# A change to a kernel

A Trainium2 kernel in Tile. Each change is traced through the code before it is run; then its result is given, and at the end why.

## The inputs

From the reference program:

~~~python
D_MODEL = 1024
BATCH = 1
SEQ = 256
DEPTH = 2
ATT_HEADS = 8
ATT_HEAD_DIM = 64
ATT_WIDTH = ATT_HEADS * ATT_HEAD_DIM
POOL_GROUPS = 4
POOL_GROUP_DIM = 64
POOL_WIDTH = POOL_GROUPS * POOL_GROUP_DIM
POOL_WINDOWS = (2, 4, 8, 16)
HGRN_HEADS = 4
HGRN_KEY_DIM = 64
HGRN_VAL_DIM = 64
HGRN_WIDTH = HGRN_HEADS * HGRN_KEY_DIM
MIX_WIDTH = ATT_WIDTH + POOL_WIDTH + HGRN_HEADS * HGRN_VAL_DIM
DILATED_GROUPS = ((128, 1), (512, 4), (2048, 16))
NUM_BUCKETS = 32
MAX_DISTANCE = 1024
HGRN_CHUNK = 64
D_FF = 2816
IN_SPLITS = (ATT_WIDTH, ATT_WIDTH, ATT_WIDTH, POOL_WIDTH,
             HGRN_WIDTH, HGRN_HEADS * HGRN_VAL_DIM, HGRN_WIDTH, HGRN_WIDTH,
             HGRN_HEADS * HGRN_VAL_DIM)
IN_COLS = sum(IN_SPLITS)
EPS = 1e-6
NEG = -1e30
kernel_name = "hybrid_dilated_pool_hgrn2_encoder"
_drawn_inputs = setup_inputs
def setup_inputs(seed: int = 0) -> dict:
    key = jax.random.key(seed)
    ks = jax.random.split(key, 20)
    nrm = lambda k, shape, sc: jax.random.normal(k, shape, jnp.float32) * sc
    return {
        "x": nrm(ks[0], (BATCH, SEQ, D_MODEL), 1.0),
        "ffn1_norm": 1.0 + nrm(ks[1], (DEPTH, D_MODEL), 0.1),
        "ffn1_w_gate": nrm(ks[2], (DEPTH, D_MODEL, D_FF), D_MODEL ** -0.5),
        "ffn1_w_up": nrm(ks[3], (DEPTH, D_MODEL, D_FF), D_MODEL ** -0.5),
        "ffn1_w_down": nrm(ks[4], (DEPTH, D_FF, D_MODEL), D_FF ** -0.5),
        "mix_norm": 1.0 + nrm(ks[5], (DEPTH, D_MODEL), 0.1),
        "w_in": nrm(ks[6], (DEPTH, D_MODEL, IN_COLS), D_MODEL ** -0.5),
        "q_norm": 1.0 + nrm(ks[7], (DEPTH, ATT_HEADS, ATT_HEAD_DIM), 0.1),
        "k_norm": 1.0 + nrm(ks[8], (DEPTH, ATT_HEADS, ATT_HEAD_DIM), 0.1),
        "rel_bias": nrm(ks[9], (NUM_BUCKETS, ATT_HEADS), 0.5),
        "pool_w": nrm(ks[10], (DEPTH, POOL_GROUPS, POOL_GROUP_DIM, POOL_GROUP_DIM), POOL_GROUP_DIM ** -0.5),
        "pool_scale": 1.0 + nrm(ks[11], (DEPTH, POOL_WIDTH), 0.1),
        "hgrn_lb_logits": nrm(ks[12], (2, DEPTH, HGRN_WIDTH), 1.0),
        "hgrn_norm": 1.0 + nrm(ks[13], (DEPTH, HGRN_VAL_DIM), 0.1),
        "w_out": nrm(ks[14], (DEPTH, MIX_WIDTH, D_MODEL), MIX_WIDTH ** -0.5),
        "ffn2_norm": 1.0 + nrm(ks[15], (DEPTH, D_MODEL), 0.1),
        "ffn2_w_gate": nrm(ks[16], (DEPTH, D_MODEL, D_FF), D_MODEL ** -0.5),
        "ffn2_w_up": nrm(ks[17], (DEPTH, D_MODEL, D_FF), D_MODEL ** -0.5),
        "ffn2_w_down": nrm(ks[18], (DEPTH, D_FF, D_MODEL), D_FF ** -0.5),
    }
def setup_inputs(seed=0):
    import zlib
    import numpy as np
    out = dict(_drawn_inputs(seed))
    spreads = {}
    factors = {'q_norm': 4.349, 'k_norm': 4.621}
    for name, (base, spread) in spreads.items():
        noise = np.random.default_rng([zlib.crc32(name.encode()), seed]).standard_normal(out[name].shape)
        drawn = base * np.exp(spread * noise) if base else spread * noise
        out[name] = __import__('jax').numpy.asarray(drawn.astype(out[name].dtype))
    for name, factor in factors.items():
        out[name] = (out[name] * factor).astype(out[name].dtype)
    return out
~~~

## The kernel

This version passes the check below.

~~~python
from contextlib import ExitStack, nullcontext
import numpy as np
import concourse.bass as bass
import concourse.tile as tile
from concourse import mybir
F32 = mybir.dt.float32
F32R = mybir.dt.float32r
U8 = mybir.dt.uint8
AF = mybir.ActivationFunctionType
ALU = mybir.AluOpType
PSUM = bass.MemoryType.PSUM
DRAM = bass.MemoryType.DRAM
P = 128
D = 1024
T = 256
KC = D // P
DFF = 2816
NB = DFF // 256
DEPTH = 2
EPS = 1e-6
NEG = -1e30
LEVELS = (1, 2, 4, 8, 16)
C_GAIN = 0
C_QG = 48
C_KG = 56
C_PS = 64
C_HN = 68
C_LB = 70
C_PW = 78
N_PRM = C_PW + 512
K_ID = 0
K_BO = 128
N_CST = 256
HALF = 1024
IN_NAMES = ("hq", "q", "k", "zh", "hg", "v")
OUT_NAMES = ("pool", "a0", "rec", "a1")
WIDE = ("q", "k", "zh", "v")
IN_STEPS = [(nm, c) for nm in IN_NAMES for c in range(4 if nm in WIDE else 2)]
ORDER = (
    (
        "c:0 ga c:1 gb c:2 uv c:3 c:4 mm:0 c:5 put:0 mm:1 up:2 ns:q c:6 put:1 c:7 mm:2 up:4 c:8 put:2 nq:0 nq:1 c:9 mm:4 up:8 ns:k put:4 "
        "c:10 c:11 mm:8 up:16 put:8 c:12 nk:0 nk:1 c:13 sc:0 mm:16 up:32 put:16 c:14 sc:1 mm:32 up:64 put:32 band "
        "c:15 sc:2 tr:0 tr:1 mm:64 up:128 put:64 c:16 sc:3 tr:2 tr:3 mm:128 put:128 join c:17 tr:4 tr:5 pool c:18 rec rn1 tr:6 "
        "c:19 rn2 tr:7 o:pool pv:0 pv:1 o:a0 pv:2 pv:3 o:rec o:a1 "
    ),
    (
        "c:0 ga c:1 gb c:2 uv c:3 c:4 c:5 mm:0 ns:q put:0 c:6 mm:1 up:2 put:1 c:7 c:8 nq:0 nq:1 mm:2 up:4 put:2 c:9 ns:k mm:4 up:8 put:4 "
        "c:10 c:11 mm:8 up:16 put:8 c:12 nk:0 nk:1 c:13 mm:16 up:32 put:16 c:14 sc:0 mm:32 up:64 put:32 band "
        "c:15 sc:1 mm:64 up:128 put:64 tr:0 c:16 sc:2 tr:1 tr:2 mm:128 put:128 join c:17 sc:3 tr:3 tr:4 pool c:18 rec rn1 tr:5 "
        "c:19 rn2 tr:6 tr:7 o:pool pv:0 pv:1 o:a0 pv:2 pv:3 o:rec o:a1 "
    ),
)
LOOK = 4
FIRST = 400
T2 = 16
FFN_HALVES = 6 * NB
IN_HALVES = 24
OUT_HALVES = 8
N_HALVES = DEPTH * (2 * FFN_HALVES + IN_HALVES + OUT_HALVES)
class Trunk:
    def __init__(self, ctx, tc, x_in, wall, prm_in, rel_in, cst_in, cst2_in, msk_in, band_in, y_out):
        self.tc, self.nc = tc, tc.nc
        self.wall, self.y_out = wall, y_out
        nc = self.nc
        pool = lambda name, bufs=1, **k: ctx.enter_context(tc.tile_pool(name=name, bufs=bufs, **k))
        self.cp = pool("const")
        self.stg = pool("stage", 4)
        self.whl = pool("whl", LOOK + 1)
        self.xp = pool("xp")
        self.wk = pool("wk", 2)
        self.mx = pool("mx")
        self.pg = pool("pg", 4, space=PSUM)
        self.py = pool("py", 4, space=PSUM)
        self.dr = pool("dr", space=DRAM)
        self.stage_t, self.split_t = {}, {}
        self.n_dma = 0
        self.n_split = 0
        self.cur = 0
        self.pending = self.then = None
        self.look = LOOK
        self.x = self.cp.tile([P, 2, D], F32, name="x")
        self.prm = self.cp.tile([P, N_PRM], F32, name="prm")
        self.cst = self.cp.tile([P, N_CST], F32, name="cst")
        self.msk = self.cp.tile([P, 2 * len(LEVELS), 64], U8, name="msk")
        self.ones = self.cp.tile([P, P], F32, name="ones")
        self.bias = self.cp.tile([P, 2, 8, T], F32, name="bias")
        self.lbc = self.cp.tile([P, 3, 4], F32, name="lbc")
        self.band = self.cp.tile([P, 4, 2, T], F32, name="band")
        self.qgs = self.cp.tile([P, 8], F32, name="qgs")
        xr = x_in.rearrange("p (t d) -> p t d", t=2)
        self.ident = self.cst[:, K_ID:K_ID + P]
        nc.scalar.dma_start(self.ident, cst_in[:, K_ID:K_ID + P])
        nc.scalar.dma_start(self.prm[:, 0:C_PW], prm_in[:, 0:C_PW])
        w0 = self.stage_t[0] = self.stg.tile([P, HALF], F32, tag="stage", name="stage")
        self.n_dma = 1
        for dh in range(2):
            s = slice(dh * 512, dh * 512 + 512)
            for tt in range(2):
                nc.sync.dma_start(self.x[:, tt, s], xr[:, tt, s])
            if dh == 0:
                for j in range(2):
                    q = slice(j * HALF // 2, (j + 1) * HALF // 2)
                    nc.sync.dma_start(w0[:, q], wall[0][:, q])
        self.feed_dma(2)
        self.prm_in, self.cst_in = prm_in, cst_in
        self.bones = self.cp.tile([P, P], F32R, name="bones")
        cols = self.cp.tile([P, 4], F32, name="cols")
        self.eps, self.one = (cols[:, n:n + 1] for n in range(2))
        nc.vector.memset(self.eps, EPS)
        nc.vector.memset(self.one, 1.0)
        nc.vector.memset(self.ones, 1.0)
        self.rel_in, self.cst2_in, self.msk_in, self.band_in = rel_in, cst2_in, msk_in, band_in
    def feed_dma(self, upto):
        nc = self.nc
        while self.n_dma <= min(upto, N_HALVES - 1):
            t = self.stg.tile([P, HALF], F32, tag="stage", name="stage")
            nc.sync.dma_start(t, self.wall[self.n_dma])
            self.stage_t[self.n_dma] = t
            self.n_dma += 1
    def feed_split(self, upto):
        while self.n_split <= min(upto, N_HALVES - 1):
            self.split_part(self.n_split, 0, HALF)
            self.n_split += 1
    def split_part(self, i, c0, c1):
        nc = self.nc
        self.feed_dma(i)
        if c0 == 0:
            self.split_t[i] = (self.whl.tile([P, HALF], F32R, tag="hi", name="whi"),
                               self.whl.tile([P, HALF], F32R, tag="lo", name="wlo"))
        (hi, lo), st, s = self.split_t[i], self.stage_t[i], slice(c0, c1)
        nc.scalar.activation(hi[:, s], st[:, s], AF.Copy)
        nc.vector.tensor_tensor(lo[:, s], st[:, s], hi[:, s].bitcast(F32), op=ALU.subtract)
    def ahead(self, i):
        self.feed_dma(i + LOOK + 4)
        self.feed_split(i + self.look)
    def mm3(self, out, wh, wl, ah, al, start, stop):
        nc = self.nc
        nc.tensor.matmul(out, lhsT=wh, rhs=ah, start=start, stop=False, skip_group_check=True)
        nc.tensor.matmul(out, lhsT=wh, rhs=al, start=False, stop=False, skip_group_check=True)
        nc.tensor.matmul(out, lhsT=wl, rhs=ah, start=False, stop=stop, skip_group_check=True)
    def mm3t(self, out, ah, al, wh, wl, start, stop):
        nc = self.nc
        nc.tensor.matmul(out, lhsT=ah, rhs=wh, start=start, stop=False, skip_group_check=True)
        nc.tensor.matmul(out, lhsT=ah, rhs=wl, start=False, stop=False, skip_group_check=True)
        nc.tensor.matmul(out, lhsT=al, rhs=wh, start=False, stop=stop, skip_group_check=True)
    def half(self, i, n):
        hi, lo = self.split_t[i]
        v = lambda t: t.rearrange("p (k c) -> p k c", k=n)
        return v(hi), v(lo)
    def late_turn(self):
        if self.pending is not None:
            self.pending()
            self.pending = None
            self.look = min(self.look + 1, LOOK)
    def gate_up(self, i0, gu, mid=None):
        for q in range(4):
            if q == 1:
                self.late_turn()
            if q == 2 and mid is not None:
                mid()
            if q == 3 and self.then is not None:
                self.then()
                self.then, self.look = None, LOOK
            self.ahead(i0 + q)
            wh, wl = self.half(i0 + q, 2)
            for tt in range(2):
                s = slice(tt * P, tt * P + P)
                for kk in range(2):
                    k = 2 * q + kk
                    self.mm3t(gu[tt], self.xh[:, k, s], self.xl[:, k, s], wh[:, kk, :], wl[:, kk, :],
                              start=(k == 0), stop=(k == KC - 1))
    def proj_pair(self, i0, accs, mid=None):
        self.ahead(i0)
        ws = [self.half(i0 + n, KC) for n in range(4)]
        order = [(kc, n) for kc in range(4) for n in range(4)] + [(kc, n) for n in range(4) for kc in range(4, KC)]
        for kc, n in order:
            if (kc, n) == (2, 0):
                self.late_turn()
            if (kc, n) == (KC - 1, 1) and mid is not None:
                mid()
            wh, wl = ws[n]
            self.mm3(accs[n // 2][:, n % 2, :], wh[:, kc, :], wl[:, kc, :], self.xh[:, kc, :], self.xl[:, kc, :],
                     start=(kc == 0 and n % 2 == 0), stop=(kc == KC - 1 and n % 2 == 1))
    def proj_half(self, i, acc, c):
        self.ahead(i)
        wh, wl = self.half(i, KC)
        for kc in range(KC):
            self.mm3(acc[:, c, :], wh[:, kc, :], wl[:, kc, :], self.xh[:, kc, :], self.xl[:, kc, :],
                     start=(kc == 0 and c == 0), stop=(kc == KC - 1 and c == 1))
    def wide_half(self, i, accs, c):
        self.ahead(i)
        wh, wl = self.half(i, 2)
        for tt in range(2):
            s = slice(tt * P, tt * P + P)
            for kk in range(2):
                k = 2 * c + kk
                self.mm3t(accs[tt], self.xh[:, k, s], self.xl[:, k, s], wh[:, kk, :], wl[:, kk, :],
                          start=(k == 0), stop=(k == KC - 1))
    def down(self, i, ys, ah, al, first, last, mid=None, post=None):
        for dh in range(2):
            self.ahead(i + dh)
            wh, wl = self.half(i + dh, 2)
            for tt in range(2):
                s = slice(tt * P, tt * P + P)
                for f in range(2):
                    self.mm3t(ys[2 * dh + tt], ah[:, f, s], al[:, f, s], wh[:, f, :], wl[:, f, :],
                              start=(first and f == 0), stop=(last and f == 1))
                if post is not None:
                    post(dh, tt)
            if dh == 0 and mid is not None:
                mid()
    def t2(self, name, dt=F32):
        return self.wk.tile([P, 2, T], dt, tag="t2", name=name, bufs=T2)
    def split(self, src):
        hi, lo = self.t2("hi", F32R), self.t2("lo", F32R)
        self.nc.scalar.activation(hi, src, AF.Copy)
        self.nc.vector.tensor_tensor(lo, src, hi.bitcast(F32), op=ALU.subtract)
        return hi, lo
    def new_xt(self):
        self.xh = self.xp.tile([P, KC, T], F32R, tag="xh", name="xh")
        self.xl = self.xp.tile([P, KC, T], F32R, tag="xl", name="xl")
        self.ss = self.wk.tile([P, 64], F32, tag="ss", name="ss", bufs=2)[:, 0:4]
        self.xps = {}
    def parts(self, stage, k, src):
        nc = self.nc
        g = self.prm[:, C_GAIN + stage * 8 + k:C_GAIN + stage * 8 + k + 1]
        nc.scalar.activation(self.xh[:, k, :], src, AF.Copy, scale=g)
        nc.vector.scalar_tensor_tensor(self.xl[:, k, :], src, g, self.xh[:, k, :].bitcast(F32),
                                       op0=ALU.mult, op1=ALU.subtract)
    def squares(self, stage, dh, tt):
        nc = self.nc
        sq = self.t2("sq").rearrange("p a t -> p (a t)")
        n = 2 * dh + tt
        nc.scalar.activation(sq, self.x[:, tt, dh * 512:dh * 512 + 512], AF.Square, accum_out=self.ss[:, n:n + 1])
        if n == 3 and stage % 3 != 2:
            self.tables = self.tc.keep_in_program_order(
                nc.scalar.preload_act_table_set("natural_log_exp_and_others"))
    def turn(self, stage, dh, tt):
        nc = self.nc
        for j in range(4):
            k = 4 * dh + j
            if tt == 0 and j % 2 == 0:
                self.xps[k // 2] = self.pg.tile([P, 2, T], F32, tag="g", name="xps")
            nc.tensor.transpose(self.xps[k // 2][:, j % 2, tt * P:tt * P + P], self.x[:, tt, k * P:k * P + P], self.ident)
        if tt == 1:
            for k in range(4 * dh, 4 * dh + 4):
                self.parts(stage, k, self.xps[k // 2][:, k % 2, :])
    def rms(self, rows=False):
        nc = self.nc
        rc = self.rc = self.wk.tile([P, 2], F32, tag="rc", name="rc", bufs=2)
        nc.vector.tensor_tensor(rc, self.ss[:, 0:2], self.ss[:, 2:4], op=ALU.add)
        with self.tc.issue_after(self.tables.ins):
            nc.scalar.activation(rc, rc, AF.Ln, scale=1.0 / D, bias=self.eps)
        nc.scalar.activation(rc, rc, AF.Exp, scale=-0.5)
        if rows:
            dg = self.wk.tile([P, 2, P], F32, tag="dg", name="dg", bufs=1)
            for tt in range(2):
                nc.vector.tensor_scalar(dg[:, tt, :], self.ident, rc[:, tt:tt + 1], None, op0=ALU.mult)
            ps = self.pg.tile([P, 512], F32, tag="g", name="rps")
            nc.tensor.matmul(ps[:, 0:T], lhsT=self.ones, rhs=dg.rearrange("p a t -> p (a t)"), start=True, stop=True)
            self.r = self.wk.tile([P, T], F32, tag="r", name="r", bufs=1)
            nc.scalar.activation(self.r, ps[:, 0:T], AF.Copy)
    def rb(self):
        return self.r[:, None, :].to_broadcast([P, 2, T])
    def ffn(self, stage, post):
        nc = self.nc
        i0 = self.cur
        seq = []
        for b in range(NB):
            seq += [("g", b), ("g+", b)]
            if b:
                seq.append(("d", b - 1))
        seq.append(("d", NB - 1))
        idx = {s: i0 + 2 * n for n, s in enumerate(seq)}
        hs = {}
        ys = None
        for b in range(NB):
            if b == 3 and stage == 0:
                self.setup_loads(silu)
            if b == 6 and stage == 0:
                self.setup()
            gu = [self.pg.tile([P, 512], F32, tag="g", name="gu") for _ in range(2)]
            self.gate_up(idx["g", b], gu, mid=turn if b == 1 else None)
            if b == 0:
                self.rms()
            g2 = self.t2("g2")
            h = self.t2("h")
            for tt in range(2):
                r = self.rc[:, tt:tt + 1]
                silu = nc.scalar.activation(g2[:, tt, :], gu[tt][:, 0:256], AF.Silu, scale=r)
                nc.vector.scalar_tensor_tensor(h[:, tt, :], gu[tt][:, 256:512], r, g2[:, tt, :], op0=ALU.mult, op1=ALU.mult)
            def turn(h=h, b=b):
                hp = self.pg.tile([P, 2, T], F32, tag="g", name="hp")
                for f in range(2):
                    for tt in range(2):
                        nc.tensor.transpose(hp[:, f, tt * P:tt * P + P], h[:, tt, f * P:f * P + P], self.ident)
                hs[b] = self.split(hp)
            if b == 0:
                ys = [self.py.tile([P, 512], F32, tag="y", name="ya") for _ in range(4)]
            else:
                self.down(idx["d", b - 1], ys, *hs[b - 1], first=(b == 1), last=False, mid=turn)
        nxt = self.xt_hook(stage)
        nxt()
        self.down(idx["d", NB - 1], ys, *hs[NB - 1], first=False, last=True,
                  post=lambda dh, tt: self.add(ys[2 * dh + tt], 0.5, dh, tt, post))
        self.cur = i0 + FFN_HALVES
    def xt_hook(self, stage):
        return self.new_xt if stage < 5 else (lambda: None)
    def add(self, y, by, dh, tt, post):
        s = self.x[:, tt, dh * 512:dh * 512 + 512]
        self.nc.vector.scalar_tensor_tensor(s, y, by, s, op0=ALU.mult, op1=ALU.add)
        post(dh, tt)
    def to_stage(self, stage):
        def post(dh, tt):
            self.squares(stage, dh, tt)
            self.late_turn()
            self.pending = lambda: self.turn(stage, dh, tt)
        return post
    def out_part(self, dh, tt):
        yr = self.y_out.rearrange("p (t d) -> p t d", t=2)
        s = slice(dh * 512, dh * 512 + 512)
        self.nc.sync.dma_start(yr[:, tt, s], self.x[:, tt, s])
    def setup_loads(self, after):
        nc = self.nc
        cst2 = self.mx.tile([32, 1024], F32, tag="dw", name="cst2", bufs=2)
        rel = self.mx.tile([32, 8], F32, tag="rel", name="rel")
        mskf = self.mx.tile([P, 2 * len(LEVELS), 64], F32, tag="Kp", name="mskf")
        with self.tc.issue_after(after.ins):
            nc.scalar.dma_start(cst2, self.cst2_in)
            nc.scalar.dma_start(rel, self.rel_in)
            nc.scalar.dma_start(self.cst[:, K_BO:], self.cst_in[:, K_BO:])
            nc.scalar.dma_start(self.prm[:, C_PW:], self.prm_in[:, C_PW:])
            nc.scalar.dma_start(mskf, self.msk_in.rearrange("p (l c) -> p l c", c=64))
            nc.scalar.dma_start(self.band, self.band_in.rearrange("p (g s t) -> p g s t", g=4, s=2))
        self.later = cst2, rel, mskf
    def setup(self):
        nc = self.nc
        cst2, rel, mskf = self.later
        nc.vector.tensor_copy(self.msk, mskf)
        nc.vector.tensor_copy(self.bones, self.cst[:, K_BO:K_BO + P])
        ps = self.pg.tile([P, 512], F32, tag="g", name="bps")
        nc.tensor.matmul(ps[0:8, :], lhsT=rel, rhs=cst2[:, 0:512], start=True, stop=True)
        brow = self.mx.tile([8, 512], F32, tag="dw", name="brow", bufs=2)
        nc.vector.scalar_tensor_tensor(brow, ps[0:8, :], -1.0, cst2[0:8, 512:1024], op0=ALU.mult, op1=ALU.subtract)
        dr = self.dr.tile([8, 512], F32, name="drow")
        nc.gpsimd.dma_start(dr, brow)
        skew = self.dr.tile([P, 8, 512], F32, name="skew")
        a, b = dr[:, :], skew[:, :, :]
        nc.gpsimd.dma_start(skew, bass.AP(tensor=a.tensor, offset=a.offset, ap=[[0, P], [512, 8], [1, 512]]))
        for qt in range(2):
            src = bass.AP(tensor=b.tensor, offset=b.offset + 255 - 128 * qt, ap=[[8 * 512 - 1, P], [512, 8], [1, 256]])
            nc.gpsimd.dma_start(self.bias[:, qt], src)
        nc.vector.scalar_tensor_tensor(self.qgs, self.prm[:, C_QG:C_QG + 8], -0.125, self.prm[:, C_KG:C_KG + 8],
                                       op0=ALU.mult, op1=ALU.mult)
    def lower_bounds(self):
        nc = self.nc
        l0 = self.prm[:, C_LB:C_LB + 4]
        l1 = self.prm[:, C_LB + 4:C_LB + 8]
        tl = lambda n: self.mx.tile([P, 4], F32, tag="lb" + n, name="lb" + n)
        m, e0, e1, s, lb, z = (tl(n) for n in ("m", "e0", "e1", "s", "lb", "z"))
        nc.vector.tensor_tensor(m, l0, l1, op=ALU.max)
        nc.vector.tensor_tensor(e0, l0, m, op=ALU.subtract)
        nc.vector.tensor_tensor(e1, l1, m, op=ALU.subtract)
        with self.tc.issue_after(self.tables.ins):
            nc.scalar.activation(e0, e0, AF.Exp)
            nc.scalar.activation(e1, e1, AF.Exp)
        nc.vector.tensor_tensor(s, e0, e1, op=ALU.add)
        nc.vector.reciprocal(s, s)
        nc.vector.tensor_tensor(e0, e0, s, op=ALU.mult)
        nc.vector.tensor_tensor(e1, e1, s, op=ALU.mult)
        nc.vector.tensor_tensor(lb, e0, e1, op=ALU.add)
        nc.vector.tensor_tensor(lb, lb, e0, op=ALU.subtract)
        nc.vector.tensor_scalar(e1, lb, -1.0, 1.0, op0=ALU.mult, op1=ALU.add)
        nc.vector.tensor_copy(self.lbc[:, 0, :], lb)
        nc.vector.tensor_copy(self.lbc[:, 2, :], e1)
        nc.vector.tensor_scalar(z, e1, 0.0, NEG, op0=ALU.is_le, op1=ALU.mult)
        nc.vector.tensor_scalar(e1, e1, 2.0 ** -40, None, op0=ALU.max)
        nc.scalar.activation(e1, e1, AF.Ln)
        nc.vector.tensor_tensor(self.lbc[:, 1, :], e1, z, op=ALU.add)
    def mixer(self, l):
        nc = self.nc
        mx, pg, py = self.mx, self.pg, self.py
        i0 = self.cur
        o0 = i0 + IN_HALVES
        V = {}
        def tl(tag, shape, dt=F32, **k):
            return mx.tile(shape, dt, tag=tag, name=tag, **k)
        def bank(name):
            return pg.tile([P, 2, T], F32, tag="g", name=name)
        def gates_evac(ga, gb):
            fl = V["fl"] = tl("dw", [P, 4, T], bufs=2)
            nc.vector.tensor_tensor(fl[:, 0:2, :], ga, self.rb(), op=ALU.mult)
            nc.vector.tensor_tensor(fl[:, 2:4, :], gb, self.rb(), op=ALU.mult)
        def gates_a():
            fl = V["fl"]
            ta = V["ta"] = tl("dw", [P, 4, T], bufs=2)
            nc.scalar.activation(ta, fl, AF.Abs)
            nc.scalar.activation(ta, ta, AF.Exp, scale=-1.0)
            nc.scalar.activation(ta, ta, AF.Ln, bias=self.one)
            nc.vector.scalar_tensor_tensor(ta, fl, 0.0, ta, op0=ALU.min, op1=ALU.subtract)
        def gates_b():
            fl, ls = V["fl"], V["ta"]
            k = V["k"] = tl("k", [P, 4, T])
            nc.vector.tensor_tensor(k, ls, fl, op=ALU.subtract)
            f = tl("dw", [P, 4, T], bufs=2)
            nc.scalar.activation(f, ls, AF.Exp)
            if l == 0:
                nc.scalar.activation(k, k, AF.Exp)
            else:
                for h in range(4):
                    nc.scalar.activation(k[:, h, :], k[:, h, :], AF.Exp, bias=self.lbc[:, 1, h:h + 1])
                    nc.vector.tensor_scalar(f[:, h, :], f[:, h, :], self.lbc[:, 2, h:h + 1], self.lbc[:, 0, h:h + 1],
                                            op0=ALU.mult, op1=ALU.add)
            V["tot", 1] = f.rearrange("p h t -> p (h t)")
        def hq_evac(acc):
            q = V["q"] = tl("q", [P, 4, T])
            r = self.r[0:64, None, 0:T].to_broadcast([64, 2, T])
            r2 = self.r[64:128, None, 0:T].to_broadcast([64, 2, T])
            nc.vector.tensor_tensor(q[0:64, 0:4:2, :], acc[0:64], r, op=ALU.mult)
            nc.vector.tensor_tensor(q[64:128, 1:4:2, :], acc[64:128], r2, op=ALU.mult)
            nc.scalar.activation(q[64:128, 0:4:2, :], q[0:64, 0:4:2, :], AF.Copy)
            nc.scalar.activation(q[0:64, 1:4:2, :], q[64:128, 1:4:2, :], AF.Copy)
        def lev_init():
            q, k, f = V["q"], V["k"], V["tot", 1].rearrange("p (h t) -> p h t", h=4)
            U = V["U"] = tl("U", [P, 4, T])
            W = V["W"] = tl("W", [P, 4, T])
            a, b = slice(0, 64), slice(64, 128)
            nc.scalar.activation(W[a], k[a], AF.Copy)
            nc.scalar.activation(U[b], k[b], AF.Copy)
            nc.vector.tensor_tensor(U[a], q[a], f[a], op=ALU.mult)
            nc.vector.tensor_tensor(W[b], q[b], f[b], op=ALU.mult)
            V["tots"] = tl("dw", [P, 4 * T], bufs=2)
        def lev_up(m):
            n = 2 * T // m
            o = 4 * T - 4 * n
            old = V["tot", m // 2].rearrange("p (n c) -> p n c", c=2)
            for nm, c in (("U", 1), ("W", 0)):
                t = V[nm].rearrange("p h t -> p (h t)").rearrange("p (n c) -> p n c", c=m)[:, :, c * m // 2:(c + 1) * m // 2]
                nc.vector.tensor_tensor(t, t, old[:, :, 1 - c:2 - c].to_broadcast([P, 4 * T // m, m // 2]), op=ALU.mult)
            if m < 128:
                new = V["tot", m] = V["tots"][:, o:o + 2 * n]
                nc.vector.tensor_tensor(new[:, :, None], old[:, :, 0:1], old[:, :, 1:2], op=ALU.mult)
        def lev_mm(m):
            if m == 0:
                ps = V["ps", m] = [py.tile([P, 512], F32, tag="y", name="lev")]
            else:
                ps = V["ps", m] = [py.tile([P, 512], F32, tag="y", name="lev") for _ in range(2)]
                U, W = V["U"], V["W"]
                dirs = ((slice(0, 64), W, U), (slice(64, 128), U, W))
            for hb in range(8):
                h, b = divmod(hb, 2)
                if m < 64:
                    for d in range(1 if m == 0 else 2):
                        for e in range(2):
                            s = slice(b * P + e * 64, b * P + e * 64 + 64)
                            a, c = (V["k"][:, h, s], V["q"][:, h, s]) if m == 0 else \
                                (dirs[d][1][dirs[d][0], h, s], dirs[d][2][dirs[d][0], h, s])
                            nc.tensor.matmul(ps[d][e * 64:e * 64 + 64, hb * 64:hb * 64 + 64], lhsT=a, rhs=c,
                                             start=(hb == 0), stop=(hb == 7), skip_group_check=True)
                    continue
                for d in range(2):
                    p, K, Q = dirs[d]
                    if m == 64:
                        s, t = (slice(b * P + e * 64, b * P + e * 64 + 64) for e in (d, 1 - d))
                        nc.tensor.matmul(ps[d][p, hb * 64:hb * 64 + 64], lhsT=K[p, h, s], rhs=Q[p, h, t],
                                         start=(hb == 0), stop=(hb == 7), skip_group_check=True)
                    elif b == 0:
                        s, t = (slice(e * P, e * P + P) for e in (d, 1 - d))
                        nc.tensor.matmul(ps[d][:, h * P:h * P + P], lhsT=K[p, h, s], rhs=Q[p, h, t],
                                         start=(h == 0), stop=(h == 3), skip_group_check=True)
        def lev_put(m):
            ps = V["ps", m]
            f = lambda t: t.rearrange("p a b -> p (a b)")
            v = lambda t: t.rearrange("p (a b) -> p a b", b=64)
            if m == 0:
                V["A"] = tl("A", [P, 8, 64])
                nc.scalar.activation(f(V["A"]), ps[0], AF.Copy)
            elif m < 32:
                for d in range(2):
                    n = 2 * LEVELS.index(m) + d
                    nc.vector.copy_predicated(V["A"], self.msk[:, n, None, :].to_broadcast([P, 8, 64]), v(ps[d]))
            elif m == 32:
                for d in range(2):
                    for e in range(2):
                        p, c = slice(e * 64 + d * 32, e * 64 + d * 32 + 32), slice((1 - d) * 32, (1 - d) * 32 + 32)
                        nc.scalar.activation(V["A"][p, :, c], v(ps[d])[p, :, c], AF.Copy)
            elif m == 64:
                V["Ad"] = tl("Ad", [P, 8, P])
                for d in range(2):
                    p, c = slice(d * 64, d * 64 + 64), slice((1 - d) * 64, (1 - d) * 64 + 64)
                    nc.scalar.activation(V["Ad"][p, :, c], v(ps[d])[p], AF.Copy)
            else:
                V["Ao"] = tl("Kp", [P, 8, P])
                for d in range(2):
                    nc.scalar.activation(f(V["Ao"][:, 4 * d:4 * d + 4]), ps[d], AF.Copy)
        def lev_join():
            for e in range(2):
                p = slice(e * 64, e * 64 + 64)
                nc.vector.tensor_copy(V["Ad"][p, :, p], V["A"][p])
        def rec_mm():
            ops = V["ops"] = bank("ops")
            vh = V["vh"]
            for hp in range(2):
                for e in range(2):
                    h = 2 * hp + e
                    for tb in range(2):
                        for n, sb in enumerate((tb, 1 - tb)):
                            A = V["Ad"][:, 2 * h + tb, :] if sb == tb else V["Ao"][:, 4 * sb + h, :]
                            nc.tensor.matmul(ops[e * 64:e * 64 + 64, hp, tb * P:tb * P + P],
                                             lhsT=vh[:, sb, h * 64:h * 64 + 64], rhs=A,
                                             start=(hp == 0 and tb == 0 and n == 0),
                                             stop=(hp == 1 and tb == 1 and n == 1), skip_group_check=True)
        def head_rs(sq, tag):
            ps = pg.tile([P, 512], F32, tag="g", name="hss")
            f = lambda t: t.rearrange("p a t -> p (a t)")
            hi, lo = sq
            nc.tensor.matmul(ps, lhsT=self.bones, rhs=f(hi), start=True, stop=False)
            nc.tensor.matmul(ps, lhsT=self.bones, rhs=f(lo), start=False, stop=True)
            rs = self.t2(tag)
            rf = rs.rearrange("p a t -> p (a t)")
            nc.scalar.activation(rf, ps, AF.Ln, scale=1.0 / 64, bias=self.eps)
            nc.scalar.activation(rf, rf, AF.Exp, scale=-0.5)
            return rs
        def rec_squares():
            sq = self.t2("sq")
            nc.scalar.activation(sq, V["ops"], AF.Square)
            V["osq"] = self.split(sq)
        def rec_norm():
            ops = V["ops"]
            rs = head_rs(V["osq"], "rrs")
            nc.vector.tensor_tensor(rs, rs, ops, op=ALU.mult)
            nc.vector.scalar_tensor_tensor(rs, rs, self.prm[:, C_HN + l:C_HN + l + 1], V["hg"],
                                           op0=ALU.mult, op1=ALU.mult)
            V["yrec"] = self.split(rs)
        def hg_evac(acc):
            hg = V["hg"] = tl("hg", [P, 2, T])
            t = self.t2("hgt")
            nc.vector.tensor_tensor(hg, acc, self.rb(), op=ALU.mult)
            nc.scalar.activation(t, hg, AF.Abs)
            nc.scalar.activation(t, t, AF.Exp, scale=-1.0)
            nc.scalar.activation(t, t, AF.Ln, bias=self.one)
            nc.vector.scalar_tensor_tensor(t, hg, 0.0, t, op0=ALU.min, op1=ALU.subtract)
            nc.scalar.activation(t, t, AF.Exp)
            nc.vector.tensor_tensor(hg, hg, t, op=ALU.mult)
        def qk_evac(which, accs):
            ss = V["ss" + which] = tl("hs", [P, 2, 8], bufs=2)
            for tt in range(2):
                z = V["z" + which, tt] = self.t2("z" + which).rearrange("p a t -> p (a t)")
                nc.scalar.activation(z, accs[tt], AF.Copy, scale=self.rc[:, tt:tt + 1])
                sq = self.t2("sq").rearrange("p a t -> p (a t)")
                nc.scalar.activation(sq, z, AF.Square)
                nc.vector.tensor_reduce(ss[:, tt, :], sq.rearrange("p (h c) -> p h c", c=64), axis=mybir.AxisListType.X, op=ALU.add)
            nc.scalar.activation(ss, ss, AF.Ln, scale=1.0 / 64, bias=self.eps)
            nc.scalar.activation(ss, ss, AF.Exp, scale=-0.5)
        def qk_scale(which):
            for tt in range(2):
                z = V["z" + which, tt].rearrange("p (h c) -> p h c", c=64)
                nc.vector.tensor_tensor(z, z, V["ss" + which][:, tt, :, None].to_broadcast([P, 8, 64]), op=ALU.mult)
        def qk_turn(which, j):
            H, L = (V[nm + which] if j else V.setdefault(nm + which, tl(nm + which, [P, 4, T], F32R)) for nm in "HL")
            tp = bank("tp")
            for n in range(2):
                for tt in range(2):
                    c = (2 * j + n) * P
                    nc.tensor.transpose(tp[:, n, tt * P:tt * P + P], V["z" + which, tt][:, c:c + P], self.ident)
            s = slice(2 * j, 2 * j + 2)
            if which == "k":
                nc.scalar.activation(H[:, s, :], tp, AF.Copy)
                nc.vector.tensor_tensor(L[:, s, :], tp, H[:, s, :].bitcast(F32), op=ALU.subtract)
                return
            for n in range(2):
                i = 2 * j + n
                g = self.qgs[:, 4 * l + i:4 * l + i + 1]
                nc.scalar.activation(H[:, i, :], tp[:, n, :], AF.Copy, scale=g)
                nc.vector.scalar_tensor_tensor(L[:, i, :], tp[:, n, :], g, H[:, i, :].bitcast(F32),
                                               op0=ALU.mult, op1=ALU.subtract)
        def tok_evac(dst, accs):
            for tt in range(2):
                nc.scalar.activation(dst[:, tt, :], accs[tt], AF.Copy, scale=self.rc[:, tt:tt + 1])
        def att_scores(hp):
            sc = [bank("sc") for _ in range(2)]
            for qt in range(2):
                s = slice(qt * P, qt * P + P)
                for n, (a, b) in enumerate(("HH", "HL", "LH")):
                    for e in range(2):
                        p = slice(e * 64, e * 64 + 64)
                        nc.tensor.matmul(sc[e][:, qt, :], lhsT=V[a + "q"][p, hp, s], rhs=V[b + "k"][p, hp, :],
                                         start=(qt == 0 and n == 0), stop=(qt == 1 and n == 2), skip_group_check=True)
            for e in range(2):
                softmax(2 * hp + e, sc[e])
        def softmax(h, sc):
            pt = V["P", h] = self.t2("P")
            st = tl("st", [P, 8], bufs=3)
            for qt in range(2):
                nc.vector.tensor_tensor_reduce(pt[:, qt, :], sc[:, qt, :], self.bias[:, qt, h, :], scale=1.0,
                                               scalar=3.0e38, op0=ALU.add, op1=ALU.min, accum_out=st[:, qt:qt + 1])
            for qt in range(2):
                nc.scalar.activation(pt[:, qt, :], pt[:, qt, :], AF.Exp, scale=-1.0, bias=st[:, qt:qt + 1],
                                     accum_out=st[:, 4 + qt:5 + qt])
            nc.vector.reciprocal(st[:, 6:8], st[:, 4:6])
            for qt in range(2):
                nc.vector.tensor_scalar(pt[:, qt, :], pt[:, qt, :], st[:, 6 + qt:7 + qt], None, op0=ALU.mult)
        def att_tr(h):
            pt = V["P", h]
            tp = py.tile([P, 2, T], F32, tag="y", name="tp")
            for kt in range(2):
                for qt in range(2):
                    nc.tensor.transpose(tp[:, kt, qt * P:qt * P + P], pt[:, qt, kt * P:kt * P + P], self.ident)
            pT = V["PT", h] = self.t2("PT")
            nc.scalar.activation(pT, tp, AF.Copy)
        def att_pv(hp):
            va = V["va"]
            if hp % 2 == 0:
                V["pv"] = bank("pv")
            pv = V["pv"]
            for kt in range(2):
                for e in range(2):
                    h = 2 * hp + e
                    nc.tensor.matmul(pv[e * 64:e * 64 + 64, hp % 2, :], lhsT=va[:, kt, h * 64:h * 64 + 64],
                                     rhs=V["PT", h][:, kt, :], start=(kt == 0 and hp % 2 == 0),
                                     stop=(kt == 1 and hp % 2 == 1), skip_group_check=True)
            if hp % 2 == 1:
                V["yatt", hp // 2] = self.split(pv)
        def pool_band():
            ps = bank("pbs")
            for j in range(2):
                for st in range(2):
                    for e in range(2):
                        g = 2 * j + e
                        nc.tensor.matmul(ps[e * 64:e * 64 + 64, j, :], lhsT=V["uh"][:, st, g * 64:g * 64 + 64],
                                         rhs=self.band[:, g, st, :], start=(j == 0 and st == 0), stop=(j == 1 and st == 1),
                                         skip_group_check=True)
            pm = V["pm"] = tl("pm", [P, 2, T])
            nc.scalar.activation(pm, ps, AF.Copy)
        def pool_out():
            ps = bank("pps")
            for n in range(2):
                c = C_PW + (2 * l + n) * P
                nc.tensor.matmul(ps[:, n, :], lhsT=self.prm[:, c:c + P], rhs=V["pm"][:, n, :], start=(n == 0),
                                 stop=(n == 1), skip_group_check=True)
            yh, yl = V["ypool"] = self.t2("yh", F32R), self.t2("yl", F32R)
            for n in range(2):
                sc = self.prm[:, C_PS + 2 * l + n:C_PS + 2 * l + n + 1]
                nc.scalar.activation(yh[:, n, :], ps[:, n, :], AF.Copy, scale=sc)
                nc.vector.scalar_tensor_tensor(yl[:, n, :], ps[:, n, :], sc, yh[:, n, :].bitcast(F32),
                                               op0=ALU.mult, op1=ALU.subtract)
        ga, gb = bank("ga"), bank("gb")
        self.proj_pair(i0, (ga, gb), mid=lambda: self.rms(rows=True))
        gates_evac(ga, gb)
        if l == 0:
            self.lower_bounds()
        V["va"] = tl("va", [P, 2, 512])
        V["uh"] = tl("uh", [P, 2, 512])
        V["vh"] = V["uh"][:, :, T:]
        ev = {
            "hq": hq_evac, "hg": hg_evac,
            "q": lambda a: qk_evac("q", a), "k": lambda a: qk_evac("k", a), "v": lambda a: tok_evac(V["va"], a),
            "zh": lambda a: tok_evac(V["uh"], a),
        }
        acc = {}
        def take(n):
            nm, c = IN_STEPS[n]
            wide = nm in WIDE
            if c == 0:
                acc[nm] = [pg.tile([P, 512], F32, tag="g", name=nm) for _ in range(2)] if wide else bank(nm)
            (self.wide_half if wide else self.proj_half)(i0 + 4 + n, acc[nm], c)
            if c == (3 if wide else 1):
                ev[nm](acc[nm])
        ys = []
        def out(nm):
            n = OUT_NAMES.index(nm)
            if n == 0:
                ys.extend(py.tile([P, 512], F32, tag="y", name="wo") for _ in range(4))
            src = V["yatt", int(nm[1])] if nm[0] == "a" else V["y" + nm]
            last = n == len(OUT_NAMES) - 1
            if last:
                self.new_xt()
            post = lambda dh, tt: self.add(ys[2 * dh + tt], 1.0, dh, tt, self.to_stage(3 * l + 2))
            self.down(o0 + 2 * n, ys, *src, first=n == 0, last=last, post=post if last else None)
        do = {
            "c": take, "ga": gates_a, "gb": gates_b, "uv": lev_init, "up": lev_up, "mm": lev_mm,
            "put": lev_put, "join": lev_join, "band": pool_band, "pool": pool_out, "ns": qk_scale, "nq": lambda j: qk_turn("q", j),
            "nk": lambda j: qk_turn("k", j), "sc": att_scores, "tr": att_tr, "pv": att_pv, "rec": rec_mm,
            "rn1": rec_squares, "rn2": rec_norm, "o": out,
        }
        for step in ORDER[l].split():
            nm, _, arg = step.partition(":")
            with self.tc.high_priority(offset=FIRST) if nm in ("ga", "gb", "uv", "up") else nullcontext():
                do[nm](*([int(arg) if arg.isdigit() else arg] if arg else []))
        self.cur = o0 + OUT_HALVES
    def body(self):
        nc = self.nc
        self.new_xt()
        idle = self.pg.tile([P, 512], F32, tag="g", name="idle")
        for _ in range(12):
            self.nc.tensor.matmul(idle[:, 0:P], lhsT=self.ones, rhs=self.ones, start=True, stop=True)
        for j in range(2):
            self.split_part(0, j * HALF // 2, (j + 1) * HALF // 2)
        self.n_split = 1
        for tt in range(2):
            self.turn(0, 0, tt)
        self.feed_dma(5)
        def second():
            for tt in range(2):
                self.turn(0, 1, tt)
        def sums():
            for dh in range(2):
                for tt in range(2):
                    self.squares(0, dh, tt)
        self.pending, self.then, self.look = second, sums, 0
        for l in range(DEPTH):
            self.ffn(3 * l, self.to_stage(3 * l + 1))
            self.mixer(l)
            self.ffn(3 * l + 2, self.to_stage(3 * l + 3) if l + 1 < DEPTH else self.out_part)
def trunk_kernel(tc, *aps):
    with ExitStack() as ctx:
        ctx.enter_context(tc.manual_schedule(engines={mybir.EngineType.SP, mybir.EngineType.PE}))
        Trunk(ctx, tc, *aps).body()
def _cols(w):
    n = w.shape[1] // P
    return w.reshape(KC, P, n, P).transpose(2, 1, 0, 3).reshape(n, P, HALF)
def _wides(w):
    return w.reshape(4, 2, P, 512).transpose(0, 2, 1, 3).reshape(4, P, HALF)
def _pairs(g, u):
    v = lambda w: w.reshape(4, 2, P, NB, 256).transpose(3, 0, 2, 1, 4)
    return np.concatenate([v(g), v(u)], axis=-1).reshape(4 * NB, P, HALF)
def _rows(w):
    n = w.shape[0] // 256
    return w.reshape(n, 2, P, 2, 512).transpose(0, 3, 2, 1, 4).reshape(2 * n, P, HALF)
def _in_order():
    a = np.arange
    part = lambda o: a(o, o + 256)
    ff, fb = part(2304), part(2560)
    gates = np.concatenate([np.concatenate([ff[64 * h:64 * h + 64], fb[64 * h:64 * h + 64]]) for h in range(4)])
    cols = dict(q=a(0, 512), k=a(512, 1024), v=a(1024, 1536), zh=np.concatenate([part(1536), part(2048)]), hq=part(1792), hg=part(2816))
    return [("gates", gates)] + [(n, cols[n]) for n in IN_NAMES]
def _out_order():
    a = np.arange
    rows = dict(a0=a(0, 256), a1=a(256, 512), pool=a(512, 768), rec=a(768, 1024))
    return np.concatenate([rows[n] for n in OUT_NAMES])
def _pack(inp):
    wall = np.empty((N_HALVES, P, HALF), np.float32)
    n = 0
    def put(a):
        nonlocal n
        wall[n:n + len(a)] = a
        n += len(a)
    for l in range(DEPTH):
        for part in ("ffn1", "mix", "ffn2"):
            if part == "mix":
                for nm, cols in _in_order():
                    put((_wides if nm in WIDE else _cols)(inp["w_in"][l][:, cols]))
                put(_rows(inp["w_out"][l][_out_order()]))
                continue
            gu = _pairs(inp[part + "_w_gate"][l], inp[part + "_w_up"][l])
            d = _rows(inp[part + "_w_down"][l])
            for b in range(NB):
                put(gu[4 * b:4 * b + 4])
                if b:
                    put(d[2 * b - 2:2 * b])
            put(d[2 * NB - 2:])
    prm = np.zeros((P, N_PRM), np.float32)
    for l in range(DEPTH):
        for s, nm in enumerate(("ffn1_norm", "mix_norm", "ffn2_norm")):
            c = C_GAIN + (3 * l + s) * 8
            prm[:, c:c + 8] = inp[nm][l].reshape(8, P).T
        prm[:, C_QG + 4 * l:C_QG + 4 * l + 4] = inp["q_norm"][l].reshape(4, P).T
        prm[:, C_KG + 4 * l:C_KG + 4 * l + 4] = inp["k_norm"][l].reshape(4, P).T
        prm[:, C_PS + 2 * l:C_PS + 2 * l + 2] = inp["pool_scale"][l].reshape(2, P).T
        prm[0:64, C_HN + l] = inp["hgrn_norm"][l]
        prm[64:128, C_HN + l] = inp["hgrn_norm"][l]
        for h in range(4):
            prm[0:64, C_LB + 4 * l + h] = inp["hgrn_lb_logits"][0, l, 64 * h:64 * h + 64]
            prm[64:128, C_LB + 4 * l + h] = inp["hgrn_lb_logits"][1, l, 64 * h:64 * h + 64]
        for n_ in range(2):
            c = C_PW + (2 * l + n_) * P
            prm[0:64, c:c + 64] = inp["pool_w"][l, 2 * n_]
            prm[64:128, c + 64:c + 128] = inp["pool_w"][l, 2 * n_ + 1]
    x = np.ascontiguousarray(inp["x"][0].reshape(2, P, D).transpose(1, 0, 2).reshape(P, 2 * D))
    return x, wall, prm
def _constants():
    cst = np.zeros((P, N_CST), np.float32)
    cst[:, K_ID:K_ID + P] = np.eye(P)
    cst[0:64, K_BO:K_BO + 64] = 1.0
    cst[64:128, K_BO + 64:K_BO + 128] = 1.0
    t, s = np.arange(T)[None, :], np.arange(T)[:, None]
    band = np.zeros((P, 4, 2, T), np.float32)
    for g, win in enumerate((2, 4, 8, 16)):
        lo, hi = np.clip(t - win // 2, 0, T), np.clip(t + win - win // 2, 0, T)
        w = ((s >= lo) & (s < hi)) / (hi - lo) - (s == t)
        band[:, g] = w.astype(np.float32).reshape(2, P, T).transpose(1, 0, 2)
    rel = np.arange(511) - 255
    n = np.abs(rel)
    large = 8 + (np.log(np.maximum(n, 1) / 8.0) / np.log(128.0) * 8).astype(np.int64)
    buck = np.where(rel > 0, 16, 0) + np.where(n < 8, n, np.minimum(large, 15))
    cnt = (n <= 64).astype(int) + (rel % 4 == 0) + (rel % 16 == 0)
    cst2 = np.zeros((32, 1024), np.float32)
    cst2[buck, np.arange(511)] = 1.0
    cst2[:8, 512:1023] = np.where(cnt > 0, np.log(np.maximum(cnt, 1)), NEG)
    s, t = np.arange(P)[:, None] % 64, np.arange(64)[None, :]
    same = lambda m: s // (2 * m) == t // (2 * m)
    msk = np.stack([same(m) & (s // m != t // m) & ((s < t) if d == 0 else (s > t)) for m in LEVELS for d in range(2)], 1)
    return cst, cst2, msk.astype(np.float32).reshape(P, 2 * len(LEVELS) * 64), band.reshape(P, 8 * T)
def kernel(**inputs):
    import concourse.bacc as bacc
    from concourse.bass_utils import run_bass_kernel_spmd
    inp = {k: np.asarray(v) for k, v in inputs.items()}
    x, wall, prm = _pack(inp)
    cst, cst2, msk, band = _constants()
    arrays = dict(x=x, w_all=wall, params=prm, rel=np.ascontiguousarray(inp["rel_bias"]), cst=cst, cst2=cst2, msk=msk, band=band)
    nc = bacc.Bacc("TRN2", target_bir_lowering=False, num_devices=1)
    args = [nc.dram_tensor(n, a.shape, mybir.dt.from_np(a.dtype), kind="ExternalInput").ap() for n, a in arrays.items()]
    args.append(nc.dram_tensor("y_t", (P, 2 * D), F32, kind="ExternalOutput").ap())
    with tile.TileContext(nc) as tc:
        trunk_kernel(tc, *args)
    r = run_bass_kernel_spmd(nc, [arrays], core_ids=[0])
    y = r.results[0]["y_t"].reshape(P, 2, D).transpose(1, 0, 2).reshape(1, T, D)
    return np.ascontiguousarray(y)
~~~

## The check

Each version is built for the chip and then run in the instruction-level simulator with its race detector on. The run must end, and the outputs must be finite and agree with the reference within bounds. A version can fail by a data race, a semaphore race, a deadlock, NaN or inf, wrong values, a read of memory that it has not written, or a refusal by the build. The simulator fills memory that was never written with NaN and refuses most reads of bytes that still belong to an earlier tile. Tile gives a tile its slot at its first write; tiles of one tag take their slots in the order in which the code first writes them, while other ready work may be reordered; a deadlock over slots is found when the kernel is built.

## Change 1, to the kernel above

~~~diff
--- before.py
+++ after.py
@@ -33,21 +33,21 @@
 N_CST = 256
 HALF = 1024
 IN_NAMES = ("hq", "q", "k", "zh", "hg", "v")
-OUT_NAMES = ("pool", "a0", "rec", "a1")
+OUT_NAMES = ("pool", "rec", "a0", "a1")
 WIDE = ("q", "k", "zh", "v")
 IN_STEPS = [(nm, c) for nm in IN_NAMES for c in range(4 if nm in WIDE else 2)]
 ORDER = (
     (
         "c:0 ga c:1 gb c:2 uv c:3 c:4 mm:0 c:5 put:0 mm:1 up:2 ns:q c:6 put:1 c:7 mm:2 up:4 c:8 put:2 nq:0 nq:1 c:9 mm:4 up:8 ns:k put:4 "
-        "c:10 c:11 mm:8 up:16 put:8 c:12 nk:0 nk:1 c:13 sc:0 mm:16 up:32 put:16 c:14 sc:1 mm:32 up:64 put:32 band "
-        "c:15 sc:2 tr:0 tr:1 mm:64 up:128 put:64 c:16 sc:3 tr:2 tr:3 mm:128 put:128 join c:17 tr:4 tr:5 pool c:18 rec rn1 tr:6 "
-        "c:19 rn2 tr:7 o:pool pv:0 pv:1 o:a0 pv:2 pv:3 o:rec o:a1 "
+        "c:10 c:11 mm:8 up:16 put:8 c:12 nk:0 nk:1 c:13 sc:0 mm:16 up:32 put:16 c:14 mm:32 up:64 put:32 band "
+        "c:15 sc:1 tr:0 tr:1 mm:64 up:128 put:64 c:16 mm:128 put:128 join c:17 rec rn1 sc:2 tr:2 tr:3 c:18 rn2 pool tr:4 tr:5 "
+        "c:19 o:pool/0 pv:0 pv:1 sc:3 o:pool/1 o:rec/0 tr:6 tr:7 o:rec/1 pv:2 pv:3 o:a0/0 o:a0/1 o:a1/0 o:a1/1 "
     ),
     (
         "c:0 ga c:1 gb c:2 uv c:3 c:4 c:5 mm:0 ns:q put:0 c:6 mm:1 up:2 put:1 c:7 c:8 nq:0 nq:1 mm:2 up:4 put:2 c:9 ns:k mm:4 up:8 put:4 "
-        "c:10 c:11 mm:8 up:16 put:8 c:12 nk:0 nk:1 c:13 mm:16 up:32 put:16 c:14 sc:0 mm:32 up:64 put:32 band "
-        "c:15 sc:1 mm:64 up:128 put:64 tr:0 c:16 sc:2 tr:1 tr:2 mm:128 put:128 join c:17 sc:3 tr:3 tr:4 pool c:18 rec rn1 tr:5 "
-        "c:19 rn2 tr:6 tr:7 o:pool pv:0 pv:1 o:a0 pv:2 pv:3 o:rec o:a1 "
+        "c:10 c:11 mm:8 up:16 put:8 c:12 nk:0 nk:1 c:13 mm:16 up:32 put:16 c:14 mm:32 up:64 put:32 sc:0 band "
+        "c:15 mm:64 up:128 put:64 sc:1 c:16 mm:128 put:128 join tr:0 tr:1 c:17 rec rn1 sc:2 tr:2 c:18 rn2 pool tr:3 tr:4 "
+        "c:19 tr:5 o:pool/0 pv:0 pv:1 sc:3 o:pool/1 o:rec/0 tr:6 tr:7 o:rec/1 pv:2 pv:3 o:a0/0 o:a0/1 o:a1/0 o:a1/1 "
     ),
 )
 LOOK = 4
@@ -196,8 +196,8 @@
                 k = 2 * c + kk
                 self.mm3t(accs[tt], self.xh[:, k, s], self.xl[:, k, s], wh[:, kk, :], wl[:, kk, :],
                           start=(k == 0), stop=(k == KC - 1))
-    def down(self, i, ys, ah, al, first, last, mid=None, post=None):
-        for dh in range(2):
+    def down(self, i, ys, ah, al, first, last, mid=None, post=None, dhs=(0, 1)):
+        for dh in dhs:
             self.ahead(i + dh)
             wh, wl = self.half(i + dh, 2)
             for tt in range(2):
@@ -498,7 +498,7 @@
                 p = slice(e * 64, e * 64 + 64)
                 nc.vector.tensor_copy(V["Ad"][p, :, p], V["A"][p])
         def rec_mm():
-            ops = V["ops"] = bank("ops")
+            ops = V["ops"] = py.tile([P, 2, T], F32, tag="y", name="ops")
             vh = V["vh"]
             for hp in range(2):
                 for e in range(2):
@@ -602,7 +602,7 @@
                 nc.vector.tensor_scalar(pt[:, qt, :], pt[:, qt, :], st[:, 6 + qt:7 + qt], None, op0=ALU.mult)
         def att_tr(h):
             pt = V["P", h]
-            tp = py.tile([P, 2, T], F32, tag="y", name="tp")
+            tp = bank("tp") if ys else py.tile([P, 2, T], F32, tag="y", name="tp")
             for kt in range(2):
                 for qt in range(2):
                     nc.tensor.transpose(tp[:, kt, qt * P:qt * P + P], pt[:, qt, kt * P:kt * P + P], self.ident)
@@ -667,16 +667,17 @@
             if c == (3 if wide else 1):
                 ev[nm](acc[nm])
         ys = []
-        def out(nm):
-            n = OUT_NAMES.index(nm)
-            if n == 0:
+        def out(part):
+            nm, dh = part.split("/")
+            n, dh = OUT_NAMES.index(nm), int(dh)
+            if n == 0 and dh == 0:
                 ys.extend(py.tile([P, 512], F32, tag="y", name="wo") for _ in range(4))
             src = V["yatt", int(nm[1])] if nm[0] == "a" else V["y" + nm]
             last = n == len(OUT_NAMES) - 1
-            if last:
+            if last and dh == 0:
                 self.new_xt()
             post = lambda dh, tt: self.add(ys[2 * dh + tt], 1.0, dh, tt, self.to_stage(3 * l + 2))
-            self.down(o0 + 2 * n, ys, *src, first=n == 0, last=last, post=post if last else None)
+            self.down(o0 + 2 * n, ys, *src, first=n == 0, last=last, post=post if last else None, dhs=(dh,))
         do = {
             "c": take, "ga": gates_a, "gb": gates_b, "uv": lev_init, "up": lev_up, "mm": lev_mm,
             "put": lev_put, "join": lev_join, "band": pool_band, "pool": pool_out, "ns": qk_scale, "nq": lambda j: qk_turn("q", j),
~~~

### Trace

1. The diff, hunk by hunk.
- `OUT_NAMES` becomes pool, rec, a0, a1: touches `_out_order` packing and the weight index `o0 + 2 * n`.
- `ORDER`: reorders sc, tr, rec, rn, pool, and splits each `o:` step by `dh`. Touches tags "g" (4 banks), "y" (4 banks), "t2" (16 slots), "hi"/"lo" (5 slots each).
- `down` gains `dhs`.
- `rec_mm`: `ops` moves from tag "g" to tag "y", shape [128,2,256] fp32, one bank.
- `att_tr`: `tp` comes from "g" once `ys` is non-empty.
- `out`: parses `name/dh`, allocates `ys` at n=0, dh=0, and calls `new_xt` at last, dh=0.

2. Weights. Does the packed order match the use? `_out_order` concatenates `rows[n] for n in OUT_NAMES`, so halves o0+0,1 are pool, +2,3 rec, +4,5 a0, +6,7 a1. The steps run pool/0, pool/1, rec/0, rec/1, a0/0, a0/1, a1/0, a1/1, i.e. indices o0+0..7 ascending. `ahead(i)` splits through i+4: five live of `LOOK + 1`. Split i+4 needs half i-1 released, and its matmuls sit earlier on PE. Packing and use agree. `"pool/0".isdigit()` is false, so the string reaches `out`.

3. Accumulation flags. pool/0 starts `ys[0]`, `ys[1]` (`first and f == 0`), pool/1 starts `ys[2]`, `ys[3]`; a1/0 and a1/1 stop them. Each is its own bank. The Trainium skill, "PSUM — Partial Sum Buffer", states that a first matmul clears written-bits only in its own bank and quadrants, so the interleaved sc, tr and pv matmuls in "g" banks leave the open groups intact. `ops` keeps its flags: the start at `hp == 0 and tb == 0 and n == 0` fires once per e, on partitions 0-63 and 64-127 separately.

4. Written before read. `att_tr(h)` needs `V["P", h]` from sc:h//2. Layer 0: sc0, sc1, tr0, tr1, sc2, tr2, tr3, tr4, tr5, sc3, tr6, tr7. Layer 1: sc0, sc1, tr0, tr1, sc2, tr2..tr5, sc3, tr6, tr7. Each has its scores. pv:0, pv:1 follow tr3 and c:19 (`va`); pv:2, pv:3 follow tr7. rec follows put:128, join and c:11 (`uh`); rn2 follows c:15 (`hg`); pool follows band; o:rec follows rn2; o:a0 follows pv:1; o:a1 follows pv:3. Every name has its writer first.

5. Tag "y". Can a write on PE need a slot that only later PE work frees? PE is under `manual_schedule`, so it runs in code order. Layer 0 tail: tp0, tp1 (freed by the ScalarE copy), lev64 ×2, lev128 ×2 (freed by put), `ops` (last read in rn2), tp2..tp5, then four `wo`. `ops` holds one bank from rec to rn2 while tp2, tp3 use the other three. rn2's `head_rs` matmuls precede o:pool/0, so all four banks can free, given a "t2" slot for `rrs` (step 7). tr6, tr7 come while all four `wo` are held; `bank("tp") if ys` sends them to "g". `ys` is the `mixer` local, assigned before the ORDER loop and extended in place, so the closure sees it. Layer 1 has tr:5 before o:pool/0, in "y".

6. Tag "g". v's two accumulators live from c:16 to c:19. Layer 0 inside that span: sc:2 takes two (total 4), freed by `tensor_tensor_reduce` into P4, P5; then `hss` and `pps`, each short. Layer 1 alike. The passing code also held `ops` here; now that is one fewer. After c:19: `pv` (freed by its split at pv:1), sc:3 ×2, tp6, tp7, second `pv`, never above four needed. Earlier: hg holds one bank c:14 to c:15, with `pbs`, and in layer 1 sc:0's pair, which frees independently of PE. Every release depends only on earlier PE work plus slots in "t2" and `mx`.

7. Tag "t2", 16 slots, layer 0. Live count means tiles whose last reader comes later in code order.
- Entry: the FFN's h, hs are read by earlier PE work; g2 and `sq` are transient. zq freed by nq:1, zk by nk:1. Count 0.
- sc:0: P0, P1 = 2. c:15: `hgt` transient. sc:1: 4.
- tr:0, tr:1: PT replaces P, 4 (PT0, PT1, P2, P3).
- rn1: sq, hi, lo peak 7, leaving 6.
- sc:2: 8. tr:2, tr:3: 8, peak 9.
- rn2: `rrs` needs the `hss` matmuls done, so the osq pair frees: 6 + rrs + yrec pair = 9, leaving 8.
- pool: yh, yl = 10. tr:4, tr:5: 10, peak 11 (PT0-5, yrec, ypool).
- pv:0, pv:1: PT0-3 free, yatt0 pair: 8. sc:3: 10. pool/1 frees two: 8. tr:6, tr:7: 8. rec/1: 6. pv:2, pv:3: 4.
The peak of 11 is under 16.

8. Does the count hold if slots went round in rotation rather than from a free pool? Counting from PT0: PT1, sq, hi, lo, P4, P5, PT2, PT3, rrs, hi, lo, yh, yl, PT4, PT5 are 15 tiles; the 16th is yatt0's hi, written after pv:1, when PT0's reader pv:0 has run. The scheduler takes slots from the free pool anyway, so this tight case closes both ways.

9. Layer 1 "t2". sc:0: 2; sc:1: 4; tr:0, tr:1: 4; rn1: 6; sc:2: 8; tr:2: 8; rn2: 8; pool: 10; tr:3..5: 10, peak 11; the tail equals layer 0. Fits.

10. First-write order within "t2". Could an in-order first write stall on later work? rn1's `sq` needs rec (earlier on PE); P4 follows it and needs sc:2; PT2 needs tr:2. `rrs` needs `hss`, which needs osq, written earlier. P6 comes after yatt0's lo, which needs pv:1, earlier on PE than sc:3. Each first write depends on code-earlier work only, so the code order itself is a valid schedule.

11. Single-buffer `mx` tags. `Ao` ("Kp"), `Ad`, `A` are read by join and rec, now earlier. `pm` is written at band and read at pool; `hg` at c:15 and rn2. None is reallocated within a layer. "st" has 3 slots, each freed inside its softmax.

12. `new_xt` at a1/0. The last readers of the old `xh`, `xl` are c:19's matmuls. The new tiles are first written by `parts` in `turn(…, 0, 1)`, run through `late_turn` during a1/1's post. The post order (0,0), (0,1), (1,0), (1,1) is unchanged, and the `dh == 0` guard keeps `ss` and `xps` from being reset between halves. `mid` is None here.

13. Legality and space. `ops` stays fp32 PSUM, read by ScalarE `Square` and by VectorE with one PSUM input (`rs` is SBUF). rn1 and rn2 are data-ordered through osq. Both PSUM tags stay one bank per tile; SBUF is unchanged.

14. Weighing. No certain fault appeared. The residual risk is a slot deadlock at build from reordering on ScalarE or VectorE, which the counts make unlikely. The riskiest new access is tr:6 and tr:7 writing PSUM while all four "y" banks hold open sums; `tp = bank("tp") if ys else …` closes it. The forecast is a pass.

Verdict before the run: it passes the check (chance of passing: 85 in 100).

### Result

The version passed the check. It also gave the right result on a Trainium2 chip.

## Why change 1 passed

A near version deadlocked:

~~~text
DeadlockException: Deadlock detected!
Tile whi_2805 (needed by I-2807, InstActivation from kernel.py::131) is waiting for a slot of tag 'hi' of pool 'whl' (bufs=5); all of that tag's slots are held by whi_2440, whi_2522, whi_2632, whi_2665, whi_2752.
Tile sc_2705 (needed by I-2707, InstMatmult from kernel.py::587) is waiting for a slot of tag 'g' of pool 'pg' (bufs=4); all of that tag's slots are held by ops_2681, sc_2704, v_2628, v_2629.
[cut]
~~~

From that version to this one:

~~~diff
--- before.py
+++ after.py
@@ -499,5 +499,5 @@
                 nc.vector.tensor_copy(V["Ad"][p, :, p], V["A"][p])
         def rec_mm():
-            ops = V["ops"] = bank("ops")
+            ops = V["ops"] = py.tile([P, 2, T], F32, tag="y", name="ops")
             vh = V["vh"]
             for hp in range(2):
~~~

The tight place is tag "g", `pool("pg", 4, space=PSUM)`: four slots. Two facts from the code decide it: PE runs in code order under `tc.manual_schedule`, and a tile keeps its slot until its last reader. The new `ORDER` puts `rec rn1 sc:2` between c:17 and c:18. The two `v` accumulators live from c:16 to c:19, and `att_scores` interleaves matmuls into two `bank("sc")` tiles.

In the near version `ops = bank("ops")` makes five tiles for four slots. The message shows it: sc_2705 waits while ops_2681, sc_2704, v_2628 and v_2629 hold all four. None can free before that matmul. The first `sc` is read after the whole score loop, `v` after c:19, and `ops` in `rec_norm`, which needs the `hss` matmuls of rn2, later on PE. The wait of whi_2805 for "hi" is likely downstream: its slots free only as PE advances.

`py.tile([P, 2, T], F32, tag="y", name="ops")` removes the fifth. In "y", `ops` is last read at rn2, before o:pool/0 and o:pool/1 take the four banks, two each at their first write. The original kernel had `bank("ops")` safely because `sc:3` came before `rec`, so no score pair was allocated while `ops` lived. The deadlock is found at build, so no program reached a chip.

The trace in hindsight. Step 6 decided it: `v` twice plus sc:2's pair is four "g" slots, with `ops` gone to "y" (step 5). It did not say that `ops` left in "g" would make five; the near version shows this. Step 4 is false in one detail: `uh` is written at c:13, the last `zh` step, not at c:11; band and rec still follow it. The peak of 11 in steps 7 and 9 is one too high by step 7's own rule, as is the 9 at tr:2 and tr:3: the last readers of a P tile are the transposes, which come before the write of its PT, so the peak is 10. The 15 tiles of step 8 recount the same. The pass settles step 14's doubt of a slot deadlock at build. The need for `bank("tp") if ys`, which step 14 ranked riskiest, is not run.

To carry over. When steps are reordered in a kernel whose PE order is fixed, count the live tiles of each PSUM tag at every allocation against `bufs`, including tiles whose last reader depends on later PE work.
